# A change to a kernel

A Trainium2 kernel in raw Bass. Each change is traced through the code before it is run; then its result is given, and at the end why.

## The inputs

From the reference program:

~~~python
D_MODEL = 1024
BATCH = 1
SEQ = 256
DEPTH = 1
DEC_BATCH = 8
DEC_SEQ = 1
PAST_LEN = 1024
PAGE_SIZE = 128
N_HEADS = 8
QK_NOPE = 64
QK_ROPE = 32
QK_DIM = QK_NOPE + QK_ROPE
V_DIM = 64
Q_LORA = 384
KV_LORA = 256
ROPE_THETA = 10000.0
Q_BLOCK = 128
CONV_W = 3
CONV_DIM = 512
CHUNK = 128
GM_GROUPS = 8
GM_DIM = 512
GM_GROUP_DIM = GM_DIM // GM_GROUPS
N_EXPERTS = 64
TOP_K = 8
N_EXPERT_GROUPS = 8
TOPK_GROUPS = 4
D_EXPERT = 256
D_SHARED = 256
ROUTED_SCALE = 2.5
TOKEN_BLOCK = 128
N_BRANCH = 3
EPS = 1e-6
OFF_Q = 0
OFF_KV = OFF_Q + Q_LORA
OFF_KR = OFF_KV + KV_LORA
OFF_CB = OFF_KR + QK_ROPE
OFF_CC = OFF_CB + CONV_DIM
OFF_CH = OFF_CC + CONV_DIM
OFF_U = OFF_CH + CONV_DIM
OFF_V = OFF_U + GM_DIM
OFF_G = OFF_V + GM_DIM
IN_DIM = OFF_G + N_BRANCH * D_MODEL
kernel_name = "hybrid_mla_conv_gmlp_moe_adaln_step"
~~~

The reference program's inputs, by name, type and shape:

~~~text
x_prompt: float32 [1, 256, 1024]
x_sample: float32 [8, 1, 1024]
cache_kv_latent: float32 [1, 80, 128, 256]
cache_k_rope: float32 [1, 80, 128, 32]
state_conv: float32 [1, 8, 2, 512]
page_table: int32 [8, 8]
c_prompt: float32 [1, 1024]
c_sample: float32 [8, 1024]
w_ada: float32 [1, 1024, 6144]
b_ada: float32 [1, 6144]
g_norm_mix: float32 [1, 1024]
g_norm_ffn: float32 [1, 1024]
w_in: float32 [1, 1024, 6304]
g_q_lat: float32 [1, 384]
w_uq: float32 [1, 384, 8, 96]
g_kv_lat: float32 [1, 256]
w_uk: float32 [1, 256, 8, 64]
w_uv: float32 [1, 256, 8, 64]
g_qk_q: float32 [1, 96]
g_qk_k: float32 [1, 96]
w_br_a: float32 [1, 512, 1024]
w_conv: float32 [1, 3, 512]
w_br_b: float32 [1, 512, 1024]
g_v_ln: float32 [1, 512]
w_spatial: float32 [1, 8, 128, 128]
b_spatial: float32 [1, 8, 128]
w_br_c: float32 [1, 512, 1024]
w_out: float32 [1, 1024, 1024]
w_router: float32 [1, 1024, 64]
b_router: float32 [1, 64]
w_e_gate: float32 [1, 64, 1024, 256]
w_e_up: float32 [1, 64, 1024, 256]
w_e_down: float32 [1, 64, 256, 1024]
w_sh_gate: float32 [1, 1024, 256]
w_sh_up: float32 [1, 1024, 256]
w_sh_down: float32 [1, 256, 1024]
~~~

## The kernel

This version passes the check below. Parts that the changes do not touch are left out, as marked.

~~~python
from contextlib import ExitStack
import numpy as np
import concourse.bass as bass
from concourse import mybir
ALU = mybir.AluOpType
ACT = mybir.ActivationFunctionType
AX = mybir.AxisListType
F32 = mybir.dt.float32
I32 = mybir.dt.int32
RMAX = bass.bass_isa.ReduceOp.max
P = 128
D = 1024
DT = D // P
NP_ = 256
NS = 8
NT = NP_ + NS
NC = 1 + NS
H = 8
NOPE, ROPE = 64, 32
QK = NOPE + ROPE
QL, KL = 384, 256
QT, KT_ = QL // P, KL // P
CW = 512
CT = CW // P
NPG = 8
NPOOL = 80
E = 64
# ... lines 28 to 33 left out
SLOT = 8 * 768
NSLOT = 4
V_BADA, V_GMIX, V_GFFN, V_GQ, V_GKV, V_GV, V_CONV, V_W00, V_GQQ, V_GQK = 0, 48, 56, 64, 67, 69, 73, 85, 89, 90
NVEC = 91
T_Q, T_KV, T_CB, T_CC, T_CH, T_U, T_V = 0, 3, 5, 9, 13, 17, 21
NTILE = 25
# ... lines 40 to 52 stand in the diff
for _s, _c in STAGES:
    BASE[_s] = _n
    _n += _c
for _s in ("moe", "fgates", "fexp"):
    assert BASE[_s] % 4 == 0, (_s, BASE[_s])
# ... lines 58 to 70 left out
for _p in range(NPAIR):
# ... lines 72 to 76 left out
    for _m in range(4 if _p else 0):
        _use("C", _p - 1, _m)
    _use("T", _p)
    for _m in range(4 if _p else 0):
        _use("C", _p - 1, _m + 4)
for _m in range(8):
    _use("C", NPAIR - 1, _m)
assert _n == BASE["fgates"]
def turn(i, n, per):
# ... lines 86 to 96 stand in the diff
    return [n for n, _ in ITEMS[b]].index(name)
def arrival(b, name):
    return 16 * sum(d for _, d in ITEMS[b][:before(b, name) + 1])
def build(nc, A, O):
    with ExitStack() as ctx:
# ... lines 102 to 105 left out
        ring = sb("ring", [P, NSLOT, SLOT])
        xT = sb("xT", [P, DT, NT])
        hT = sb("hT", [P, DT, NT])
        sq = sb("sq", [P, DT, NT])
        pT = sb("pT", [P, NTILE, NT])
# ... lines 111 to 122 left out
        bsp = sb("bsp", [P, CT, P])
# ... lines 124 to 129 left out
        oaT = sb("oaT", [P, CT, NT])
        ptab = sb("ptab", [1, NS * NPG], I32)
# ... lines 132 to 135 left out
        olat = sb("olat", [P, KT_, H, NS])
# ... lines 137 to 141 left out
        scr = pT[:, 0:QT, :].rearrange("p t n -> p (t n)")[:, 0:512]
        qrp = pT[:, 0:QT, :].rearrange("p t n -> p (t n)")[:, 512:768].rearrange("p (q x) -> p q x", q=NS)
# ... lines 144 to 148 left out
        zp = sb("zp", [P, CT, 2 + NP_])
        zs = sb("zs", [P, CT, NS, 3])
        lg = sb("lg", [P, 3, E])
        ch = sb("ch", [P, 3, E])
# ... lines 153 to 160 left out
        kTf = kT[:].rearrange("p h t -> p (h t)")
        acts = kTf[:, 0:4 * NT].rearrange("p (a f t) -> p a f t", a=2, f=2)
# ... lines 163 to 170 left out
        sqf = sq[:].rearrange("p h t -> p (h t)")
# ... lines 172 to 179 left out
        orow = ksq[:, :, 0:KL]
        otmp = ksq[:, :, KL:KL + NG]
        xs = sqf[:, 0:2 * D].rearrange("p (a c) -> p a c", a=2)
        qTf = qT[:].rearrange("p h t -> p (h t)")
        xTs = qTf[:, 0:2 * D].rearrange("p (a k c) -> p a k c", a=2, k=DT)
        yrow = vtok[:].rearrange("p a c -> p (a c)")
        free_p = pT[:].rearrange("p t n -> p (t n)")[:, DT * NT:NTILE * NT]
# ... lines 187 to 190 left out
        actT = oaf[:, 2 * FE:3 * FE].rearrange("p (f c) -> p f c", f=FT)
        idw = oaf[:, 3 * FE:3 * FE + NT]
        gtm = ksq[:].rearrange("p a c -> p (a c)")[:, 0:3 * P].rearrange("p (j c) -> p j c", j=3)
        actg = kTf[:, 4 * NT:8 * NT].rearrange("p (a f t) -> p a f t", a=2, f=2)
# ... lines 195 to 200 stand in the diff
            n = int(np.prod(dims))
            ap = ring[:, b, at:at + n]
            if len(dims) == 2:
                return ap.rearrange("p (a b) -> p a b", a=dims[0])
            return ap.rearrange("p (a b c) -> p a b c", a=dims[0], b=dims[1])
        wuq = part(2, 0, QT, H * QK)
        wuk = part(2, QT * H * QK, KT_, H * NOPE)
        wuv = part(2, QT * H * QK + KT_ * H * NOPE, KT_, H * NOPE)
        wukT = part(3, 0, H, KL)[0:NOPE]
        wspT = part(3, H * KL, 8, P)
# ... lines 211 to 217 stand in the diff
        pC = ctx.enter_context(nc.psum_tensor("pC", [P, 512], F32))
        pD = ctx.enter_context(nc.psum_tensor("pD", [P, 512], F32))
        full = [sem(f"bank_full{i}") for i in range(4)]
        free = [sem(f"bank_free{i}") for i in range(4)]
        wgt = [sem(f"slot_filled{i}") for i in range(NSLOT)]
        used = [sem(f"slot_used{i}") for i in range(NSLOT)]
# ... lines 224 to 227 left out
        d_rows = sem("latent_rows")
# ... lines 229 to 235 left out
        s = {n: sem(n) for n in (
            "consts", "onecol", "csig", "csilu", "ada_mm", "ada", "sq1", "var1", "rs1", "h1", "in_done", "gsig",
# ... lines 238 to 240 left out
            "pv", "orow", "olat", "oa_s",
            "asc", "atr", "aout", "amx", "aexp", "anorm", "aPT", "oa", "z", "conv", "vcen", "sqv", "varv", "rsv", "vn", "vntok", "sg", "wsp",
            "merged", "x1", "sq2", "var2", "rs2", "h2", "lsig", "gates", "gatesT", "gsel", "gbc", "gbc_used",
# ... lines 244 to 255 left out
        def _(sp):
            sp.dma_start(cT[:], A["cT"]).then_inc(d_in, 16)
            sp.dma_start(vec[:], A["vec"]).then_inc(d_in, 16)
            sp.dma_start(xT[:], A["xT"]).then_inc(d_in, 16)
            sp.dma_start(ptab[:], A["ptab"]).then_inc(d_ptab, 16)
            def cols(w, c0, nc_):
                return w.rearrange("(k p) c -> p k c", p=P)[:, :, c0:c0 + nc_]
            def reuse(b, name):
                sp.wait_ge(used[b], before(b, name))
            def ada_item(x):
                b = ADA_SLOT[x]
                if x >= 4:
                    reuse(b, f"ada{x}")
                sp.dma_start(part(b, 0, DT, 512), cols(A["w_ada"], x * 512, 512)).then_inc(wgt[b], 16)
            for x in range(4):
                ada_item(x)
            reuse(0, "in0")
            sp.dma_start(part(0, 0, DT, 672), cols(A["w_in"], 0, 672)).then_inc(wgt[0], 16)
            for j, (b, name) in enumerate(((1, "cb"), (2, "cc"), (3, "ch"), (0, "u"), (1, "v"))):
                reuse(b, name)
                sp.dma_start(part(b, 0, DT, 512), cols(A["w_in"], 672 + j * 512, 512)).then_inc(wgt[b], 16)
            ada_item(4)
            reuse(2, "mla")
            sp.dma_start(wuq, A["w_uq"]).then_inc(wgt[2], 16)
            sp.dma_start(wuk, A["w_uk"]).then_inc(wgt[2], 16)
            sp.dma_start(wuv, A["w_uv"]).then_inc(wgt[2], 16)
            for x in range(5, 12):
                ada_item(x)
            reuse(3, "late")
            sp.dma_start(wukT, A["w_ukT"]).then_inc(wgt[3], 16)
            sp.dma_start(wspT, A["wspT"]).then_inc(wgt[3], 16)
            sp.wait_ge(d_ptab, 16)
            def page(x):
                return sp.value_load(ptab[0:1, bass.ds(x, 1)], min_val=0, max_val=NPOOL - 1)
            with sp.Fori(0, NS // 2) as i:
                for b in range(2):
                    sp.wait_ge(used[b], i + before(b, "pages"))
# ... lines 293 to 308 stand in the diff
                    sp.dma_start(part(2 + hf, y * CT * 512, CT, 512), A[f"w_br_{x}"].rearrange("(k p) c -> p k c", p=P)
                                 [:, :, hf * 512:(hf + 1) * 512]).then_inc(wgt[2 + hf], 16)
# ... lines 311 to 319 stand in the diff
            out_w(0)
            def expert(b, g, u, d, wd):
                gu = part(b, 0, DT, 2 * FE)
                sp.dma_start(gu[:, :, 0:FE], g.rearrange("(k p) c -> p k c", p=P)).then_inc(wgt[b], 16)
                sp.dma_start(gu[:, :, FE:2 * FE], u.rearrange("(k p) c -> p k c", p=P)).then_inc(wgt[b], 16)
                sp.dma_start(part(b, 2 * DT * FE, FT, D), d.rearrange("(k p) c -> p k c", p=P)).then_inc(wd, 16)
            def one(w, e):
# ... lines 327 to 337 stand in the diff
                reuse(b, "exp")
                routed(b, b)
            with sp.Fori(1, E // 4) as i:
                for b0 in (0, 2):
                    for b in (b0, b0 + 1):
                        sp.wait_ge(used[b], i * 2 + (before(b, "exp") - 1))
                        gu = part(b, 0, DT, 2 * FE)
                        for u, w in enumerate(("w_e_gate", "w_e_up")):
                            sp.dma_start(gu[:, :, u * FE:(u + 1) * FE], one(w, i * 4 + b)
                                         .rearrange("(k p) c -> p k c", p=P)).then_inc(wgt[b], 16)
                    for b in (b0, b0 + 1):
                        sp.wait_ge(used[b], i * 2 + before(b, "exp"))
                        sp.dma_start(part(b, 2 * DT * FE, FT, D), one("w_e_down", i * 4 + b)
                                     .rearrange("(k p) c -> p k c", p=P)).then_inc(wgd[b], 16)
            sp.wait_ge(s["flag"], 1)
            with sp.If(sp.value_load(flag[0:1, 0:1], min_val=0, max_val=1) >= 1):
                with sp.Fori(0, E // 4) as i:
                    for b in range(4):
                        sp.wait_ge(used[b], i + (before(b, "exp") + 2 * (E // 4)))
                        routed(b, i * 4 + b)
            sp.wait_ge(s["yout"], 1)
            sp.dma_start(O["yT"], hT[:]).then_inc(d_y, 16)
            sp.wait_ge(d_y, 16)
            sp.wait_ge(d_out, 16 * 4)
            sp.wait_ge(d_vout, 16 * 2)
        @block.gpsimd
        def _(pool):
            nc.gpsimd.memset(csig[:], 0.0).then_inc(s["consts"], 1)
            pool.dma_start(fold[:], A["fold"]).then_inc(d_fold, 16)
# ... lines 367 to 372 left out
            for t, n in ((ident, "ident"), (swapm, "swapm"), (cosT, "cosT"), (sinT, "sinT"), (mask, "mask"),
                         (bsp, "bsp"),
                         (brou, "brou"), (wrou, "w_router"), (fold2, "fold2")):
                pool.dma_start(t[:], A[n]).then_inc(d_late, 16)
            pool.dma_start(zs[:, :, :, 0:2], A["stateT"]).then_inc(d_late, 16)
            pool.wait_ge(d_late, 16 * 10)
            pool.wait_ge(wgt[3], arrival(3, "late"))
# ... lines 380 to 382 left out
            pool.dma_start(O["ckvT"], pT[:, T_KV:T_KV + KT_, :]).then_inc(d_out, 16)
# ... lines 384 to 386 left out
            for t, n in ((toki[:], "toki"), (tri, "tri"), (iota, "iota")):
                pool.dma_start(t, A[n]).then_inc(d_tabs, 16)
            pool.wait_ge(s["z"], 1)
            pool.dma_start(O["convP"], zp[:, :, NP_:NP_ + 2]).then_inc(d_out, 16)
            pool.dma_start(O["convS"], zs[:, :, :, 1:3]).then_inc(d_out, 16)
# ... lines 392 to 404 stand in the diff
            pool.wait_ge(s["h2tok"], 6)
            for j, m in enumerate((P, P, NS)):
                pool.dma_start(h2rows[j * P:j * P + m, :], h2tok[0:m, j, :]).then_inc(d_tok, 16)
            pool.wait_ge(s["pmax"], 1)
            nc.gpsimd.partition_all_reduce(pall[:], pmax[:], P, RMAX).then_inc(s["pall"], 1)
            pool.wait_ge(d_tok, 16 * 3)
            def gather(q, i):
# ... lines 412 to 416 left out
                nc.gpsimd.indirect_dma_start(
                    out=xs[:, q % 2, :], out_offset=None, in_=h2rows,
                    in_offset=bass.IndirectOffsetOnAxis(ap=idx[:, q % 2:q % 2 + 1], axis=0)).then_inc(d_x[q % 2], 16)
# ... lines 420 to 426 left out
        def _(pe):
            def enter(n, i=None, per=0):
                b, k = bank(n)
                if i is not None:
                    pe.wait_ge(free[b], i * (per // 4) + k)
                elif k:
                    pe.wait_ge(free[b], k)
                return bk[b]
            def through(n, b):
                pe.wait_ge(full[n % 4], n // 4 + 1)
                pe.sem_inc(used[b], 1)
            def mm(out, lhsT, rhs, start, stop):
                return nc.tensor.matmul(out, lhsT, rhs, start=start, stop=stop)
            def sumsq(stage, src, nt, kp=P):
                n = BASE[stage]
                t = enter(n)
# ... lines 443 to 445 left out
            def ada_item(x):
                b = ADA_SLOT[x]
                n = BASE["ada0"] + x if x < 4 else BASE[f"ada{x - x % 2}"] + x % 2
                t = enter(n)
                pe.wait_ge(wgt[b], arrival(b, f"ada{x}"))
                w = part(b, 0, DT, 512)
# ... lines 452 to 455 left out
                through(n, b)
# ... lines 457 to 476 left out
            sumsq("norm1", sq, DT)
            pe.wait_ge(s["h1"], 2)
            pe.wait_ge(wgt[0], arrival(0, "in0"))
            w = part(0, 0, DT, 672)
            for m in range(6):
                n = BASE["in0"] + m
                t = enter(n)
                for k in range(DT):
                    if m < 5:
                        last = mm(t[:, 0:NT], w[:, k, m * P:(m + 1) * P], hT[:, k, :], k == 0, k == DT - 1)
                    else:
                        last = mm(t[NOPE:QK, 0:NT], w[:, k, 640:672], hT[:, k, :], k == 0, k == DT - 1)
                last.then_inc(full[n % 4], 1)
            through(n, 0)
            for c, (b, name) in enumerate(((1, "cb"), (2, "cc"), (3, "ch"), (0, "u"), (1, "v"))):
                pe.wait_ge(wgt[b], arrival(b, name))
# ... lines 493 to 509 left out
            pe.wait_ge(wgt[2], arrival(2, "mla"))
# ... lines 511 to 538 left out
            def keys(q, js):
                b = q % 2
                pe.wait_ge(wgt[b], (q // 2) * (16 * NPG) + arrival(b, "pages"))
# ... lines 542 to 574 left out
            mm(t[:, 0:H * NS], ones[0:QK, :], sq[0:QK, 0, 0:H * NS], True, True).then_inc(full[n % 4], 1)
            pe.wait_ge(s["qsg"], 1)
            pe.wait_ge(wgt[3], arrival(3, "late"))
# ... lines 578 to 588 left out
            def scores(q):
                b = q % 2
                n = BASE[f"ksc{q}"]
                t = enter(n)
                pe.wait_ge(wgt[b], (q // 2) * (16 * NPG) + arrival(b, "pages"))
# ... lines 594 to 600 left out
            def scores_fold(q):
                n = BASE[f"ksc{q}"]
# ... lines 603 to 608 left out
            def a_scores(h):
# ... lines 610 to 612 left out
                mm(pB[:, P:3 * P], qT[0:QK, h, P:NP_], kT[0:QK, h, 0:NP_], True, True).then_inc(s["asc"], 1)
# ... lines 614 to 620 left out
            def a_values(h):
                o = 64 * (h % 2)
                pe.wait_ge(s["aPT"], h + 1)
                if h:
                    pe.wait_ge(s["oa"], h)
# ... lines 626 to 629 left out
            def gmlp(step_):
                n = BASE[step_]
                if step_ == "vmean":
                    t = enter(n)
                    for k in range(CT):
                        last = mm(t[:, 0:NT], ones[:], pT[:, T_V + k, :], k == 0, k == CT - 1)
                    last.then_inc(full[n % 4], 1)
                elif step_ == "vvar":
                    pe.wait_ge(s["sqv"], 1)
                    sumsq("vvar", vsq, CT)
                elif step_ == "vtr":
                    pe.wait_ge(s["vn"], 1)
                    for b in range(2):
                        n = BASE["vtr"] + b
                        t = enter(n)
                        for k in range(CT):
                            last = nc.tensor.transpose(t[:, k * P:(k + 1) * P], vn[:, k, b * P:(b + 1) * P], ident[:])
                        last.then_inc(full[n % 4], 1)
                else:
                    pe.wait_ge(s["wsp"], 1)
                    pe.wait_ge(s["vntok"], 2)
                    for c in range(CT):
                        n = BASE["spat"] + c
                        t = enter(n)
# ... lines 654 to 659 left out
                    through(n, 3)
# ... lines 661 to 663 left out
            pe.sem_inc(used[0], 1)
            for q in range(NS):
                a_scores(q)
                if q + 1 < NS:
                    scores(q + 1)
                    keys(q + 1, range(0, 4))
                    scores_fold(q + 1)
                a_transpose(q)
# ... lines 672 to 684 stand in the diff
                        q = 4 * g + o
                        last = mm([pC, pD][g][32 * o:32 * o + H, 0:KL], sp_[:, q, j, :], pgR[q][:, j, :],
# ... lines 687 to 693 stand in the diff
                t = enter(n)
                pe.wait_ge(s["orow"], 4 * g + 4)
                for k in range(KT_):
                    last = nc.tensor.transpose(t[:, k * P:(k + 1) * P], orow[:, g, k * P:(k + 1) * P], ident[:])
                last.then_inc(full[n % 4], 1)
            pe.wait_ge(s["olat"], 2)
            for c in range(CT):
                n = BASE["uvs"] + c
                t = enter(n)
                for o in range(2):
                    h = 2 * c + o
                    for k in range(KT_):
                        last = mm(t[o * 64:(o + 1) * 64, 0:NS], wuv[:, k, h * NOPE:(h + 1) * NOPE], olat[:, k, h, :],
# ... lines 707 to 734 stand in the diff
                                  src[b][:, k, :], k == 0, k == CT - 1)
                    last.then_inc(full[n % 4], 1)
                if m % 4 == 3:
                    through(n, 2 + hf)
            pe.wait_ge(s["merged"], DT)
            for m in range(DT):
                b = 2 + m // 4
                if m % 4 == 0:
                    pe.wait_ge(wgt[b], arrival(b, f"out{m // 4}"))
                n = BASE["out"] + m
                t = enter(n)
                for k in range(DT):
                    last = mm(t[:, 0:NT], part(b, 0, DT, 512)[:, k, (m % 4) * P:(m % 4 + 1) * P], mg[:, k, :],
                              k == 0, k == DT - 1)
                last.then_inc(full[n % 4], 1)
                if m % 4 == 3:
                    through(n, b)
            pe.wait_ge(s["sq2"], 1)
            sumsq("norm2", sq, DT)
            pe.wait_ge(s["h2"], 2)
            for j, m in enumerate((P, P, NS)):
                n = BASE["rout"] + j
                t = enter(n)
                for k in range(DT):
                    last = mm(t[0:m, 0:E], hT[:, k, j * P:j * P + m], wrou[:, k, :], k == 0, k == DT - 1)
                last.then_inc(full[n % 4], 1)
            for j, m in enumerate((P, P, NS)):
                for hf in range(2):
                    n = BASE["h2tr"] + 2 * j + hf
                    t = enter(n)
                    for k in range(4):
                        last = nc.tensor.transpose(t[0:m, k * P:(k + 1) * P], hT[:, 4 * hf + k, j * P:j * P + m], ident[:])
                    last.then_inc(full[n % 4], 1)
            def dense_up(b, n0, i):
                w = part(b, 0, DT, 2 * FE)
                for f in range(FT):
                    for u in range(2):
                        n = n0 + 2 * f + u
                        t = enter(n, i, 48)
                        for k in range(DT):
                            c0 = u * FE + f * P
                            last = mm(t[:, 0:NT], w[:, k, c0:c0 + P], hT[:, k, :], k == 0, k == DT - 1)
                        last.then_inc(full[n % 4], 1)
            def dense_down(b, n0, i, par):
                w = part(b, 2 * DT * FE, FT, D)
                for m in range(DT):
                    n = n0 + m
                    t = enter(n, i, 48)
# ... lines 783 to 789 left out
                pe.sem_inc(used[b], 1)
            pe.wait_ge(wgt[2], arrival(2, "shared"))
            dense_up(2, BASE["shgu"], None)
            pe.wait_ge(s["gates"], 1)
            pe.wait_ge(d_tabs, 16 * 3)
            n = BASE["pos"]
            t = enter(n)
            for j, m in enumerate((P, P, NS)):
                for i in range(j + 1):
                    kk = (P, P, NS)[i]
                    last = mm(t[0:m, j * E:(j + 1) * E], (ones if i < j else tri)[0:kk, 0:m], ch[0:kk, i, :],
# ... lines 801 to 803 left out
            dense_down(2, BASE["shdn"], None, 1)
            for n in range(BASE["pad"], BASE["pad"] + PAD):
                enter(n)
# ... lines 807 to 812 left out
            def gates_tr(q, i):
# ... lines 814 to 816 left out
                for j, m in enumerate((P, P, NS)):
# ... lines 818 to 828 left out
            def up(p, i):
# ... lines 830 to 832 left out
                for b in sl:
                    pe.wait_ge(wgt[b], turn(i, arrival(b, "exp") + 32 * (p // 2), 16))
# ... lines 835 to 846 left out
            def down(p, i):
# ... lines 848 to 851 left out
                for hf in range(2):
# ... lines 853 to 857 left out
                    last.then_inc(s[f"dn{hf}"], 1)
                pe.wait_ge(s["dn1"], turn(i, p + 1, 1))
                for b in sl:
                    pe.sem_inc(used[b], 1)
# ... lines 862 to 870 left out
            def pair(p, i=None):
# ... lines 872 to 879 left out
                for x in range(2):
                    pe.sem_inc(used[2 * (p % 2) + x], 1)
# ... lines 882 to 896 left out
            with pe.If(pe.value_load(flag[0:1, 0:1], min_val=0, max_val=1) >= 1):
# ... lines 898 to 906 left out
                with pe.Fori(0, E // 4) as i:
                    for b in range(4):
                        par = b % 2
                        n0 = BASE["fexp"] + 12 * b
                        pe.wait_ge(wgt[b], i * 32 + (arrival(b, "exp") + 32 * (E // 4)))
# ... lines 912 to 918 left out
        def _(act):
            chain = [0]
            def link(ins):
                chain[0] += 1
                ins.then_inc(c_act, 1)
                act.wait_ge(c_act, chain[0])
            def fulls(n):
                b, k = bank(n)
                act.wait_ge(full[b], k + 1)
                return bk[b]
            act.wait_ge(d_in, 16 * 3)
            act.wait_ge(s["consts"], 1)
            nc.scalar.activation(csig[:, :, 0:NC], cT[:], ACT.Sigmoid).then_inc(s["csig"], 1)
            nc.scalar.activation(sq[:], xT[:], ACT.Square).then_inc(s["sq1"], 1)
# ... lines 933 to 942 left out
            for m in range(5):
                n = BASE["in0"] + m
                t = fulls(n)
                nc.scalar.activation(pT[:, m, :], t[:, 0:NT], ACT.Copy).then_inc(free[n % 4], 1)
# ... lines 947 to 953 left out
            nc.scalar.activation(sq[:, 0:QT + KT_, :], pT[:, T_Q:T_Q + QT + KT_, :], ACT.Square).then_inc(s["sqq"], 1)
            for j in range(20):
                n = BASE["in1"] + j
                t = fulls(n)
                nc.scalar.activation(pT[:, T_CB + j, :], t[:, 0:NT], ACT.Copy).then_inc(free[n % 4], 1)
# ... lines 959 to 967 left out
            for h in range(H):
                n = BASE["q"] + h
                t = fulls(n)
# ... lines 971 to 974 left out
            for h in range(H):
                n = BASE["k"] + h
                t = fulls(n)
# ... lines 978 to 983 left out
            nc.scalar.activation(sq[0:QK, :, :], kT[0:QK, :, :], ACT.Square).then_inc(s["sqh"], 1)
            ada_rows((10, 11))
            for b in range(2):
                n = BASE["v"] + b
                t = fulls(n)
# ... lines 989 to 991 left out
            def squares(q, js):
                for j in js:
                    n = BASE[f"know{q}"] + j if q or j < 4 else BASE["know0b"] + j - 4
                    t = fulls(n)
# ... lines 996 to 1005 left out
            nc.scalar.activation(pT[0:QK, T_CC:T_CC + H, :], qT[0:QK, :, :], ACT.Square).then_inc(s["sqh"], 1)
# ... lines 1007 to 1010 left out
            def score_rows(q):
                n = BASE[f"ksc{q}"]
                t = fulls(n)
# ... lines 1014 to 1017 left out
            for q in range(NS):
# ... lines 1019 to 1029 left out
                if h:
                    act.wait_ge(s["aout"], h)
                nc.scalar.activation(aPT, pC[:, 0:3 * P], ACT.Copy).then_inc(s["aPT"], 1)
                if q + 1 < NS:
                    squares(q + 1, (4, 5, 6, 7))
# ... lines 1035 to 1047 stand in the diff
                        nc.scalar.activation(vntok[:, b, :], t[:], ACT.Copy).then_inc(s["vntok"], 1)
                        act.wait_ge(s["vntok"], b + 1)
# ... lines 1050 to 1058 stand in the diff
                    nc.scalar.activation(orow[32 * o:32 * o + H, g, :], [pC, pD][g][32 * o:32 * o + H, 0:KL], ACT.Copy
                                         ).then_inc(s["orow"], 1)
            for c in range(CT):
                n = BASE["uvs"] + c
                t = fulls(n)
# ... lines 1064 to 1078 stand in the diff
            nc.scalar.activation(rstd[:], rstd[:], ACT.Sqrt).then_inc(s["rs2"], 1)
            for j, m in enumerate((P, P, NS)):
                n = BASE["rout"] + j
                t = fulls(n)
                nc.scalar.activation(lg[0:m, j, :], t[0:m, 0:E], ACT.Sigmoid).then_inc(s["lsig"], 1)
                act.wait_ge(s["lsig"], j + 1)
                act.sem_inc(free[n % 4], 1)
            for j, m in enumerate((P, P, NS)):
                for hf in range(2):
                    n = BASE["h2tr"] + 2 * j + hf
                    t = fulls(n)
                    nc.scalar.activation(h2tok[0:m, j, hf * 512:(hf + 1) * 512], t[0:m, :], ACT.Copy
                                         ).then_inc(s["h2tok"], 1)
                    act.wait_ge(s["h2tok"], 2 * j + hf + 1)
# ... lines 1093 to 1106 left out
            silu(BASE["shgu"], 1, None, 0)
            for n in range(BASE["pad"], BASE["pad"] + PAD):
# ... lines 1109 to 1116 left out
            def tokens_e(q, i):
                for hf in range(2):
                    n = USE["X", q, hf]
                    empty(n, i, xTs[:, q % 2, 4 * hf:4 * hf + 4, :], bk[n % 4][:].rearrange("p (k c) -> p k c", k=4))
# ... lines 1121 to 1141 left out
            with act.If(act.value_load(flag[0:1, 0:1], min_val=0, max_val=1) >= 1):
                n = BASE["fgates"]
                t = fulls(n)
# ... lines 1145 to 1154 left out
        def _(dve):
            chain = [0, c_dve]
            def link(ins):
                chain[0] += 1
                ins.then_inc(chain[1], 1)
                dve.wait_ge(chain[1], chain[0])
            def fulls(n):
                b, k = bank(n)
                dve.wait_ge(full[b], k + 1)
                return bk[b]
# ... lines 1165 to 1171 left out
            def rows(ap, k):
# ... lines 1173 to 1192 left out
            def modulate(dst, j, rs, done):
# ... lines 1194 to 1200 left out
                V.tensor_tensor(dst[:, :, NP_:NT], dst[:, :, NP_:NT], ada[:, j, :, 1:NC], ALU.add).then_inc(done, 1)
# ... lines 1202 to 1235 left out
            V.tensor_copy(kT[R, :, :], rows(krT[R, 1, :], H)).then_inc(s["kfull"], 1)
# ... lines 1237 to 1246 left out
            def page_sums(q, js):
                for j in js:
                    dve.wait_ge(s["ksq"], NPG * q + j + 1)
                    V.tensor_reduce(out=kss[:, q, j, :], in_=ksq[:, j % 2, :].rearrange("p (h d) -> p h d", h=H),
                                    op=ALU.add, axis=AX.X).then_inc(s["ksq_used"], 1)
            def head_var(stage, x):
                n = BASE[stage]
                t = fulls(n)
                link(V.tensor_scalar(hinv[:, x, :], t[0:H, 0:NT], 1.0 / QK, EPS, ALU.mult, ALU.add))
# ... lines 1256 to 1258 left out
            def head_norm(stage, dst, g):
                for h in range(H):
                    n = BASE[stage] + h
                    t = fulls(n)
# ... lines 1263 to 1273 left out
            link(V.tensor_tensor(sq[0:QK, 0, 0:H * NS].rearrange("p (h s) -> p h s", h=H), qT[0:QK, :, NP_:NT],
# ... lines 1275 to 1282 left out
            t = fulls(n)
# ... lines 1284 to 1286 left out
            t = fulls(n)
# ... lines 1288 to 1293 left out
            def conv(k):
                out = pT[:, T_CC:T_CC + CT, :]
                w = [vec[:, V_CONV + j * CT + k:V_CONV + j * CT + k + 1] for j in range(3)]
                V.tensor_scalar(out[:, k, 0:NP_], zp[:, k, 0:NP_], w[0], None, ALU.mult)
                link(V.tensor_scalar(out[:, k, NP_:NT], zs[:, k, :, 0], w[0], None, ALU.mult))
                for j in (1, 2):
                    V.scalar_tensor_tensor(out=out[:, k, 0:NP_], in0=zp[:, k, j:j + NP_], scalar=w[j],
                                           in1=out[:, k, 0:NP_], op0=ALU.mult, op1=ALU.add)
                    link(V.scalar_tensor_tensor(out=out[:, k, NP_:NT], in0=zs[:, k, :, j], scalar=w[j],
                                                in1=out[:, k, NP_:NT], op0=ALU.mult, op1=ALU.add))
                link(V.tensor_tensor(pT[:, T_CB + k, :], pT[:, T_CB + k, :], out[:, k], ALU.mult))
            def rotary_squares(q):
                b = q % 2
                dve.wait_ge(wgt[b], (q // 2) * (16 * NPG) + arrival(b, "pages"))
# ... lines 1308 to 1310 left out
                link(V.tensor_reduce(out=krss[:, q, :], in_=krsq, op=ALU.add, axis=AX.X))
            rotary_squares(0)
            for q in range(NS):
# ... lines 1314 to 1316 left out
                dve.wait_ge(s["asc"], h + 1)
                link(V.tensor_tensor(am, pB[:, 0:3 * P], mask[:], ALU.add))
# ... lines 1319 to 1327 left out
                V.tensor_scalar(aP[:, 0:P], aP[:, 0:P], arc[:, 0:1], None, ALU.mult)
                V.tensor_scalar(aP[:, P:3 * P], aP[:, P:3 * P], arc[:, 1:2], None, ALU.mult).then_inc(s["anorm"], 1)
                if q + 1 < NS:
                    page_sums(q + 1, range(2, NPG))
# ... lines 1332 to 1346 stand in the diff
                    for k in range(CT):
                        last = V.scalar_tensor_tensor(out=vn[:, k, :], in0=vn[:, k, :],
                                                      scalar=vec[:, V_GV + k:V_GV + k + 1], in1=rstd[:],
# ... lines 1350 to 1356 stand in the diff
                        link(V.tensor_tensor(big[:, c, 0:NP_].rearrange("p (b t) -> p b t", b=2),
                                             t[:, 0:NP_].rearrange("p (b t) -> p b t", b=2), rows(bsp[:, c, :], 2), ALU.add))
                        dve.sem_inc(free[n % 4], 1)
                        link(V.tensor_scalar(big[:, c, NP_:NT], vn[:, c, NP_:NT], vec[:, V_W00 + c:V_W00 + c + 1],
                                             bsp[:, c, 0:1], ALU.mult, ALU.add))
                    link(V.tensor_tensor(pT[:, T_U:T_U + CT, :], pT[:, T_U:T_U + CT, :], big[:, 0:CT, :], ALU.mult))
                    dve.sem_inc(s["sg"], 1)
# ... lines 1364 to 1366 left out
            link(V.tensor_tensor(kssp, kssp, lanes(krss[:].rearrange("p q j -> p (q j)"), H), ALU.add))
            link(V.tensor_scalar(kss, kss, 1.0 / QK, EPS, ALU.mult, ALU.add))
# ... lines 1369 to 1378 left out
            for q in range(NS):
                last = V.tensor_tensor(ssc[:, q], ssc[:, q], rows(samx[:, q], NPG), ALU.subtract)
# ... lines 1381 to 1383 left out
            link(V.tensor_reduce(out=ssum, in_=sp_.rearrange("p q j h -> p q h j"), op=ALU.add, axis=AX.X))
# ... lines 1385 to 1387 left out
            link(V.tensor_tensor(stot, pB[:, 0:NG].rearrange("p (q h) -> p q h", q=NS), eself, ALU.add))
            link(V.reciprocal(stot, stot))
            for k in range(KT_):
                last = V.tensor_tensor(otmp[:, k].rearrange("p (q h) -> p q h", q=NS), eself,
                                       lanes(pT[:, T_KV + k, NP_:NT], H), ALU.mult)
            link(last)
            for g in range(2):
                n = BASE["otr"] + g
                t = fulls(n)
                for k in range(KT_):
                    ot = otmp[:, k, g * 4 * H:(g + 1) * 4 * H].rearrange("p (q h) -> p q h", q=4)
                    link(V.tensor_tensor(ot, ot, t[:, k * P:(k + 1) * P].rearrange("p (q x) -> p q x", q=4)[:, :, 0:H],
                                         ALU.add))
                    link(V.tensor_tensor(olat[:, k, :, 4 * g:4 * g + 4].rearrange("p h q -> p q h"), ot,
                                         stot[:, 4 * g:4 * g + 4], ALU.mult))
                dve.sem_inc(free[n % 4], 1)
# ... lines 1404 to 1417 stand in the diff
                                       in1=xT[:, m, 0:NP_], op0=ALU.mult, op1=ALU.add)
                link(V.tensor_tensor(sq[:, 7, 0:NS], ps[:, NP_:NT], ada[:, j, m, 1:NC], ALU.mult))
                link(V.tensor_tensor(dst[:, m, NP_:NT], sq[:, 7, 0:NS], xT[:, m, NP_:NT], ALU.add))
            for m in range(DT):
                n = BASE["out"] + m
                t = fulls(n)
# ... lines 1424 to 1426 left out
            inv_var("norm2", D, rstd[:])
            dve.sem_inc(s["var2"], 1)
            modulate(hT, 3, s["rs2"], s["h2"])
            dve.wait_ge(s["lsig"], 3)
            for j, m in enumerate((P, P, NS)):
                link(V.tensor_tensor(ch[0:m, j], lg[0:m, j], brou[0:m], ALU.add))
                for g in range(8):
                    last = V.max(top[0:m, j, g, :], ch[0:m, j, g * 8:(g + 1) * 8])
                link(last)
                link(V.tensor_tensor(gsc[0:m, j, 0:8], top[0:m, j, :, 0], top[0:m, j, :, 1], ALU.add))
# ... lines 1437 to 1443 left out
                g3 = lanes(gms[0:m, j, 0:8], 8)
                c3 = ch[0:m, j].rearrange("p (g e) -> p g e", g=8)
                m3 = cm[0:m, j].rearrange("p (g e) -> p g e", g=8)
                link(V.tensor_tensor(m3, c3, g3, ALU.add))
                link(V.max(gtop[0:m, j], cm[0:m, j]))
                link(V.match_replace(out=ch[0:m, j], in_to_replace=gtop[0:m, j], in_values=cm[0:m, j],
                                     imm_value=-3 * BIG))
                link(V.tensor_scalar(ch[0:m, j], ch[0:m, j], -3 * BIG, None, ALU.is_equal))
                link(V.tensor_tensor(lg[0:m, j], lg[0:m, j], ch[0:m, j], ALU.mult))
                link(V.tensor_reduce(out=wsum[0:m, j:j + 1], in_=lg[0:m, j], op=ALU.add, axis=AX.X))
                link(V.reciprocal(wsum[0:m, j:j + 1], wsum[0:m, j:j + 1]))
                link(V.tensor_scalar(lg[0:m, j], lg[0:m, j], wsum[0:m, j:j + 1], ROUTED, ALU.mult, ALU.mult))
            dve.sem_inc(s["gates"], 1)
            for f in range(FT):
                n = BASE["shgu"] + 2 * f + 1
                t = fulls(n)
# ... lines 1460 to 1464 left out
            n = BASE["pos"]
            t = fulls(n)
            for j, m in enumerate((P, P, NS)):
                link(V.tensor_tensor(posm[0:m, j], t[0:m, j * E:(j + 1) * E], ch[0:m, j], ALU.mult))
# ... lines 1469 to 1472 left out
            at = [0, None, c_dve]
            def step(ins):
                at[0] += 1
                ins.then_inc(c_dve, 1)
                dve.wait_ge(c_dve, at[0] if at[1] is None else at[1] + at[0])
            def build_gates(q, i):
                e = 2 * q if i is None else i * 8 + 2 * q
                for x in range(2):
                    for j, m in enumerate((P, P, NS)):
                        last = V.tensor_scalar(gtm[0:m, j, CAP * x:CAP * (x + 1)], iota[0:m, :],
                                               posm[0:m, j, bass.ds(e + x, 1)], lg[0:m, j, bass.ds(e + x, 1)],
# ... lines 1484 to 1491 left out
            def add(q, i, ms):
                for m in ms:
                    n = USE["C", q, m]
                    dve.wait_ge(full[n % 4], turn(i, n // 4 + 1, 3))
                    V.tensor_tensor(yacc[:, m, :], yacc[:, m, :], bk[n % 4][:, 0:NT], ALU.add).then_inc(free[n % 4], 1)
# ... lines 1497 to 1574 left out
def _constants():
    pos = np.concatenate([np.arange(NP_), np.full(NS, NPG * P)]).astype(np.float32)
# ... lines 1577 to 1599 left out
def kernel(**inputs):
# ... lines 1601 to 1635 left out
    A = {k: nc.dram_tensor(f"in_{k}", v.shape, mybir.dt.from_np(v.dtype), kind="ExternalInput").ap()
# ... lines 1637 to 1650 left out
~~~

## The check

Each version is built for the chip and then run in the instruction-level simulator with its race detector on. The run must end, and the outputs must be finite and agree with the reference within bounds. A version can fail by a data race, a semaphore race, a deadlock, NaN or inf, wrong values, a read of memory that it has not written, or a refusal by the build. The simulator fills memory that was never written with NaN and refuses most reads of bytes that still belong to an earlier tile. The race detector takes semaphore waits and drains, with what follows from them, as order. Queue order serves between TensorE's matmuls and transposes, except in the row-tile case below; on another engine it does not order a compute instruction's write after an earlier compute instruction's read, whatever the distance. It also counts as data races, when nothing orders them, two engines on one PSUM bank and 32-partition quadrant, reads included; two matmuls from different row tiles of one tiling mode into one bank and quadrant; and two Pool instructions in which different Q7 cores both read or both write the same 16 partitions, the cores being counted from each operand's start partition. A wait on an engine's compute instruction covers its earlier compute instructions. Most reads of SBUF or PSUM bytes last written under another tensor's name are refused, padding included.

## Change 1, to the kernel above

~~~diff
--- before.py
+++ after.py
@@ -40,13 +40,15 @@
 PAD = 3
 KNOW = []
 for _q in range(NS):
-    KNOW += ([(f"ksc{_q + 1}", 1), (f"know{_q + 1}", NPG)] if _q + 1 < NS else []) + {1: [("vmean", 1)], 3: [("vvar", 1)], 4: [("vtr", 2)], 5: [("spat", 4)]}.get(_q, [])
+    KNOW += ([(f"ksc{_q + 1}", 1), (f"know{_q + 1}", NPG)] if _q + 1 < NS else []) + {0: [("vmean", 1)], 1: [("vvar", 1)], 2: [("vtr", 2)], 3: [("spat", 4)]}.get(_q, [])
+BRANCH = []
+for _m in range(DT):
+    BRANCH += ([(f"bg{_m + 2}", 3)] if _m + 2 < DT else []) + [(f"bo{_m}", 3)]
 STAGES = [("ada0", 4), ("norm1", 1), ("in0", 6), ("in1", 20), ("cqn", 1), ("kvn", 1), ("krs", 1), ("ada4", 2),
           ("q", 8), ("ada6", 2), ("k", 8), ("ada8", 2), ("ada10", 2), ("v", 2), ("qswap", 8), ("ksum", 1),
           ("know0", NPG // 2), ("kinv", 8), ("qsum", 1), ("know0b", NPG // 2), ("qinv", 8), ("self", 1), ("qlat", 1),
           ("ksc0", 1)] + KNOW + [
-          ("otr", 2), ("uvs", 4),
-          ("br", 48), ("out", 8), ("norm2", 1), ("rout", 3), ("h2tr", 6), ("shgu", 4), ("pos", 1), ("shdn", 8), ("pad", PAD),
+          ("bg0", 3), ("bg1", 3), ("otr", 2), ("uvs", 4)] + BRANCH + [("out", 8), ("norm2", 1), ("rout", 3), ("h2tr", 6), ("shgu", 4), ("pos", 1), ("shdn", 8), ("pad", PAD),
           ("moe", 8 + 12 * (E // 2 - 3) + 11 + 9 + 8), ("fgates", 4), ("fexp", 12 * E)]
 BASE = {}
 _n = 0
@@ -86,11 +88,11 @@
     return n if i is None else i * (4 * per) + n
 PAGES = [("pages", NPG)] * 4
 ITEMS = [[(n, 1) for n in ("ada0", "in0", "u", "ada5", "ada8", "ada10")] + PAGES
-         + [("rows1", 0), ("g0", 3), ("g2", 3), ("exp", 2)],
+         + [("rows0", 0), ("g1", 3), ("g3", 3), ("exp", 2)],
          [(n, 1) for n in ("ada1", "cb", "v", "ada6", "ada9", "ada11")] + PAGES
-         + [("rows2", 2 * NPG), ("g1", 3), ("g3", 3), ("exp", 2)],
+         + [("rows1", 3 * NPG), ("g2", 3), ("exp", 2)],
          [("ada2", 1), ("cc", 1), ("mla", 3), ("br0", 3), ("out0", 1), ("shared", 3), ("exp", 2)],
-         [(n, 1) for n in ("ada3", "ch", "ada4", "ada7")] + [("late", 2), ("rows0", 0), ("br1", 3), ("out1", 1),
+         [(n, 1) for n in ("ada3", "ch", "ada4", "ada7")] + [("late", 2), ("g0", 3), ("br1", 3), ("out1", 1),
                                                            ("exp", 2)]]
 ADA_SLOT = (0, 1, 2, 3, 3, 0, 1, 3, 0, 1, 0, 1)
 def before(b, name):
@@ -195,6 +197,7 @@
         vn = pT[:, T_V:T_V + CT, :]
         vsq = pT[:, T_CH:T_CH + CT, :]
         vntok = vsq.rearrange("p k t -> p (k t)")[:, 0:2 * CW].rearrange("p (b c) -> p b c", b=2)
+        gs = [pT[:, T_CC:T_CC + 3, :], pT[:, T_CC + 3:T_CC + 6, :], sq[:, 0:3, :]]
         mg = qT
         yacc = pT[:, 0:DT, :]
         def part(b, at, *dims):
@@ -211,7 +214,8 @@
         PGW = (KT_ + 1) * P + ROPE
         pgT = [part(b, 0, NPG, PGW) for b in range(2)]
         RS = NPG * KL
-        pgR = [part((3, 0, 1)[q // 3], (q % 3) * RS, NPG, KL) for q in range(NS)]
+        pgR = [part(q // 3, (q % 3) * RS, NPG, KL) for q in range(6)]
+        pgR += [qTf[:, 0:RS].rearrange("p (j c) -> p j c", j=NPG), kTf[:, 0:RS].rearrange("p (j c) -> p j c", j=NPG)]
         bk = [ctx.enter_context(nc.psum_tensor(f"bank{i}", [P, 512], F32)) for i in range(4)]
         pA = ctx.enter_context(nc.psum_tensor("pA", [P, 512], F32))
         pB = ctx.enter_context(nc.psum_tensor("pB", [P, 512], F32))
@@ -293,16 +297,17 @@
                     for j in range(NPG):
                         sp.dma_start(pgT[b][:, j], A["poolT"][bass.ds(page(i * (2 * NPG) + (b * NPG + j)), 1)]
                                      .rearrange("o p c -> (o p) c")).then_inc(wgt[b], 16)
-            reuse(1, "rows2")
-            for x in range(2 * NPG):
-                sp.dma_start(ring[:, 1, x * KL:(x + 1) * KL], A["poolR"][bass.ds(page(6 * NPG + x), 1)]
-                             .rearrange("o r c -> (o r) c")).then_inc(wgt[1], 16)
             def gates_w(x):
-                b = x % 2
+                b = (3, 0, 1, 0)[x]
                 reuse(b, f"g{x}")
                 for y in range(3):
                     sp.dma_start(part(b, y * DT * 256, DT, 256), cols(A["w_in"], GATE0 + y * D + x * 256, 256)
                                  ).then_inc(wgt[b], 16)
+            gates_w(0)
+            reuse(1, "rows1")
+            for x in range(3 * NPG):
+                sp.dma_start(ring[:, 1, x * KL:(x + 1) * KL], A["poolR"][bass.ds(page(3 * NPG + x), 1)]
+                             .rearrange("o r c -> (o r) c")).then_inc(wgt[1], 16)
             def branch_w(hf):
                 reuse(2 + hf, f"br{hf}")
                 for y, x in enumerate("abc"):
@@ -311,9 +316,8 @@
             def out_w(hf):
                 reuse(2 + hf, f"out{hf}")
                 sp.dma_start(part(2 + hf, 0, DT, 512), cols(A["w_out"], hf * 512, 512)).then_inc(wgt[2 + hf], 16)
-            gates_w(0)
+            gates_w(1)
             branch_w(0)
-            gates_w(1)
             branch_w(1)
             gates_w(2)
             gates_w(3)
@@ -327,11 +331,11 @@
                 return A[w][bass.ds(e, 1)].rearrange("o r c -> (o r) c")
             def routed(b, e):
                 expert(b, *(A[w][e] if isinstance(e, int) else one(w, e) for w in ("w_e_gate", "w_e_up", "w_e_down")), wgd[b])
+            reuse(1, "exp")
+            routed(1, 1)
             reuse(0, "exp")
             routed(0, 0)
             out_w(1)
-            reuse(1, "exp")
-            routed(1, 1)
             reuse(2, "shared")
             expert(2, A["w_sh_gate"], A["w_sh_up"], A["w_sh_down"], wgt[2])
             for b in (3, 2):
@@ -392,13 +396,14 @@
             pool.wait_ge(s["vn"], 1)
             pool.dma_start(O["vnP"], vn[:, :, P:NP_]).then_inc(d_vout, 16)
             pool.dma_start(O["vnS"], vn[:, :, NP_:NT]).then_inc(d_vout, 16)
-            for r, b in enumerate((3, 0)):
-                pool.wait_ge(used[b], before(b, f"rows{r}"))
-                for x in range(3 * NPG):
-                    at = r * 3 * NPG + x
-                    pg = pool.value_load(ptab[0:1, at:at + 1], min_val=0, max_val=NPOOL - 1)
-                    pool.dma_start(ring[:, b, x * KL:(x + 1) * KL], A["poolR"][bass.ds(pg, 1)]
-                                   .rearrange("o r c -> (o r) c")).then_inc(d_rows, 16)
+            for at in [*range(3 * NPG), *range(6 * NPG, 8 * NPG)]:
+                if at == 0:
+                    pool.wait_ge(used[0], before(0, "rows0"))
+                if at == 6 * NPG:
+                    pool.wait_ge(s["asc"], H)
+                pg = pool.value_load(ptab[0:1, at:at + 1], min_val=0, max_val=NPOOL - 1)
+                pool.dma_start(pgR[at // NPG][:, at % NPG, :], A["poolR"][bass.ds(pg, 1)]
+                               .rearrange("o r c -> (o r) c")).then_inc(d_rows, 16)
             pool.wait_ge(s["smx"], 1)
             nc.gpsimd.partition_all_reduce(samx.rearrange("p q h -> p (q h)"), smx.rearrange("p q h -> p (q h)"), P, RMAX
                                            ).then_inc(s["allmx"], 1)
@@ -672,13 +677,28 @@
                 if q + 1 < NS:
                     keys(q + 1, range(4, NPG))
                 a_values(q)
-                for step_ in {1: ("vmean",), 3: ("vvar",), 4: ("vtr",), 5: ("spat",)}.get(q, ()):
+                for step_ in {0: ("vmean",), 1: ("vvar",), 2: ("vtr",), 3: ("spat",)}.get(q, ()):
                     gmlp(step_)
+            def gates(m):
+                x = m // 2
+                b = (3, 0, 1, 0)[x]
+                pe.wait_ge(wgt[b], arrival(b, f"g{x}"))
+                for y in range(3):
+                    n = BASE[f"bg{m}"] + y
+                    t = enter(n)
+                    for k in range(DT):
+                        last = mm(t[:, 0:NT], part(b, y * DT * 256, DT, 256)[:, k, (m % 2) * P:(m % 2 + 1) * P],
+                                  hT[:, k, :], k == 0, k == DT - 1)
+                    last.then_inc(full[n % 4], 1)
+                if m % 2:
+                    through(n, b)
+            gates(0)
+            gates(1)
             pe.wait_ge(s["psumd"], 1)
             mm(pB[:, 0:NS * H], ones[:], ssum.rearrange("p q h -> p (q h)"), True, True).then_inc(s["tot_mm"], 1)
             pe.wait_ge(s["oa"], H)
-            pe.wait_ge(d_rows, 16 * 6 * NPG)
-            pe.wait_ge(wgt[1], arrival(1, "rows2"))
+            pe.wait_ge(d_rows, 16 * 5 * NPG)
+            pe.wait_ge(wgt[1], arrival(1, "rows1"))
             for g in range(2):
                 for j in range(NPG):
                     for o in range(4):
@@ -687,7 +707,7 @@
                                   j == 0, j == NPG - 1)
                 last.then_inc(s["pv"], 1)
             pe.wait_ge(s["pv"], 2)
-            for b in (3, 0, 1):
+            for b in (0, 1):
                 pe.sem_inc(used[b], 1)
             for g in range(2):
                 n = BASE["otr"] + g
@@ -707,28 +727,19 @@
                                   k == 0, k == KT_ - 1)
                 last.then_inc(full[n % 4], 1)
             through(n, 2)
-            pe.wait_ge(s["oa"], H)
-            pe.wait_ge(s["oa_s"], CT)
             pe.wait_ge(s["conv"], 1)
             pe.wait_ge(s["sg"], 1)
             src = [oaT[:, :, :], pT[:, T_CB:T_CB + CT, :], pT[:, T_U:T_U + CT, :]]
             for m in range(DT):
-                gb, hf = m // 2 % 2, m // 4
-                if m % 2 == 0:
-                    pe.wait_ge(wgt[gb], arrival(gb, f"g{m // 2}"))
+                if m + 2 < DT:
+                    gates(m + 2)
+                if m == 0:
+                    pe.wait_ge(s["oa_s"], CT)
+                hf = m // 4
                 if m % 4 == 0:
                     pe.wait_ge(wgt[2 + hf], arrival(2 + hf, f"br{hf}"))
                 for b in range(3):
-                    n = BASE["br"] + 6 * m + b
-                    t = enter(n)
-                    for k in range(DT):
-                        last = mm(t[:, 0:NT], part(gb, b * DT * 256, DT, 256)[:, k, (m % 2) * P:(m % 2 + 1) * P],
-                                  hT[:, k, :], k == 0, k == DT - 1)
-                    last.then_inc(full[n % 4], 1)
-                if m % 2:
-                    through(n, gb)
-                for b in range(3):
-                    n = BASE["br"] + 6 * m + 3 + b
+                    n = BASE[f"bo{m}"] + b
                     t = enter(n)
                     for k in range(CT):
                         last = mm(t[:, 0:NT], part(2 + hf, b * CT * 512, CT, 512)[:, k, (m % 4) * P:(m % 4 + 1) * P],
@@ -1035,13 +1046,13 @@
                 act.wait_ge(s["aout"], h + 1)
                 o = 64 * (h % 2)
                 nc.scalar.activation(oaT[o:o + 64, h // 2, 0:NP_], pD[o:o + 64, 0:NP_], ACT.Copy).then_inc(s["oa"], 1)
-                if q == 2:
+                if q == 0:
                     act.wait_ge(s["vcen"], 1)
                     nc.scalar.activation(vsq, vn, ACT.Square).then_inc(s["sqv"], 1)
-                if q == 3:
+                if q == 1:
                     act.wait_ge(s["varv"], 1)
                     nc.scalar.activation(rstd[:], rstd[:], ACT.Sqrt).then_inc(s["rsv"], 1)
-                if q == 4:
+                if q == 2:
                     for b in range(2):
                         n = BASE["vtr"] + b
                         t = fulls(n)
@@ -1050,9 +1061,21 @@
                         act.sem_inc(free[n % 4], 1)
             act.wait_ge(s["kss"], 1)
             nc.scalar.activation(kss, kss, ACT.Sqrt).then_inc(s["rstds"], 1)
+            def gate_sigmoids(m):
+                for b in range(3):
+                    n = BASE[f"bg{m}"] + b
+                    t = fulls(n)
+                    if m >= 3:
+                        act.wait_ge(s["merged"], m - 2)
+                    nc.scalar.activation(gs[m % 3][:, b, :], t[:, 0:NT], ACT.Sigmoid).then_inc(s["gsig"], 1)
+                    act.wait_ge(s["gsig"], 3 * m + b + 1)
+                    act.sem_inc(free[n % 4], 1)
+            act.wait_ge(s["sg"], 1)
+            gate_sigmoids(0)
             act.wait_ge(s["ssub"], 1)
             nc.scalar.activation(sp_, ssc, ACT.Exp).then_inc(s["pexp"], 1)
             nc.scalar.activation(eself, ssub, ACT.Exp).then_inc(s["pexp"], 1)
+            gate_sigmoids(1)
             for g in range(2):
                 act.wait_ge(s["pv"], g + 1)
                 for o in range(4):
@@ -1064,15 +1087,9 @@
                 nc.scalar.activation(oaT[:, c, NP_:NT], t[:, 0:NS], ACT.Copy).then_inc(s["oa_s"], 1)
                 act.wait_ge(s["oa_s"], c + 1)
                 act.sem_inc(free[n % 4], 1)
-            for m in range(DT):
-                for b in range(3):
-                    n = BASE["br"] + 6 * m + b
-                    t = fulls(n)
-                    if m >= 2:
-                        act.wait_ge(s["merged"], m - 1)
-                    nc.scalar.activation(sq[:, 3 * (m % 2) + b, :], t[:, 0:NT], ACT.Sigmoid).then_inc(s["gsig"], 1)
-                    act.wait_ge(s["gsig"], 3 * m + b + 1)
-                    act.sem_inc(free[n % 4], 1)
+            act.wait_ge(s["olat"], 2)
+            for m in range(2, DT):
+                gate_sigmoids(m)
             act.wait_ge(s["x1"], 1)
             nc.scalar.activation(sq[:], xT[:], ACT.Square).then_inc(s["sq2"], 1)
             act.wait_ge(s["var2"], 1)
@@ -1332,15 +1349,16 @@
                 dve.wait_ge(s["anorm"], h + 1)
                 if q < CT:
                     conv(q)
-                if q == 1:
+                if q == 0:
                     n = BASE["vmean"]
                     t = fulls(n)
                     link(V.tensor_scalar(rstd[:], t[:, 0:NT], 1.0 / CW, None, ALU.mult))
                     dve.sem_inc(free[n % 4], 1)
                     link(V.tensor_tensor(vn, vn, rows(rstd[:], CT), ALU.subtract))
                     dve.sem_inc(s["vcen"], 1)
-                if q == 3:
+                if q == CT - 1:
                     dve.sem_inc(s["conv"], 1)
+                if q == 1:
                     inv_var("vvar", CW, rstd[:])
                     dve.sem_inc(s["varv"], 1)
                     dve.wait_ge(s["rsv"], 1)
@@ -1350,7 +1368,7 @@
                                                       op0=ALU.mult, op1=ALU.mult)
                     link(last)
                     dve.sem_inc(s["vn"], 1)
-                if q == 5:
+                if q == 4:
                     for c in range(CT):
                         n = BASE["spat"] + c
                         t = fulls(n)
@@ -1404,14 +1422,14 @@
                 dve.sem_inc(s["olat"], 1)
             for m in range(DT):
                 for b in range(3):
-                    n = BASE["br"] + 6 * m + 3 + b
+                    n = BASE[f"bo{m}"] + b
                     t = fulls(n)
                     dve.wait_ge(s["gsig"], 3 * m + b + 1)
-                    gs = sq[:, 3 * (m % 2):3 * (m % 2) + 3, :]
-                    link(V.tensor_tensor(gs[:, b, :], t[:, 0:NT], gs[:, b, :], ALU.mult))
+                    g = gs[m % 3]
+                    link(V.tensor_tensor(g[:, b, :], t[:, 0:NT], g[:, b, :], ALU.mult))
                     dve.sem_inc(free[n % 4], 1)
-                link(V.tensor_tensor(gs[:, 0, :], gs[:, 0, :], gs[:, 1, :], ALU.add))
-                link(V.tensor_tensor(mg[:, m, :], gs[:, 0, :], gs[:, 2, :], ALU.add))
+                link(V.tensor_tensor(g[:, 0, :], g[:, 0, :], g[:, 1, :], ALU.add))
+                link(V.tensor_tensor(mg[:, m, :], g[:, 0, :], g[:, 2, :], ALU.add))
                 dve.sem_inc(s["merged"], 1)
             def residual(dst, ps, j, m):
                 V.scalar_tensor_tensor(out=dst[:, m, 0:NP_], in0=ps[:, 0:NP_], scalar=ada[:, j, m, 0:1],
~~~

### Trace

1. The hunks, in the diff's order.
- KNOW: vmean, vvar, vtr and spat move from q = 1, 3, 4, 5 to q = 0, 1, 2, 3. BRANCH interleaves bg and bo stages.
- ITEMS: slots 0, 1 and 3 get new orders (rows0/g1/g3, rows1/g2, g0).
- `gs`: three gate buffers, in pT tiles 9-11, pT tiles 12-14 and sq 0-2.
- `pgR`: q = 6 and 7 move into qT and kT.
- SP: gates_w uses slots 3, 0, 1, 0; rows1 carries 24 pages; routed(1,1) comes earlier.
- Pool: 24 pages after `used[0]`, 16 more after `asc` reaches 8, all on d_rows.
- PE: gmlp at q = 0..3; `gates(m)` runs two tiles ahead; new d_rows total; slot 3 is not released after pv.
- ACT: square, root and vntok copies at q = 0, 1, 2; `gate_sigmoids`.
- DVE: vmean at q = 0, vvar at q = 1, spat at `q == 4`; merging uses gs[m % 3].

2. Stage totals. BRANCH holds 6 bg groups and 8 bo groups, so 42 banks' worth, plus bg0 and bg1 for 6, giving the old 48. KNOW keeps its total. The `% 4` assertions on moe, fgates and fexp therefore see the same bases.

3. Slot counts. `before(0,"rows0")` is 6+4 = 10, g1 is 11, g3 is 12, exp is 13. For slot 1, rows1 is 10, g2 is 11, exp is 12. For slot 3, g0 is 5, br1 is 6, out1 is 7, exp is 8. PE releases slots 0 and 1 after pv. `through(n, b)` in gates(1), gates(3), gates(5), gates(7) releases slots 3, 0, 1, 0. The counts agree.

4. Rows. RS = 8*256 = 2048, and three fill 6144 = SLOT exactly. qT and kT hold 8*264 = 2112 per partition, above 2048. Pool issues 24+16 = 40 DMAs = 5*NPG, matching `16 * 5 * NPG`. Page index 3*NPG+x covers q = 3, 4, 5. Could q = 6's rows land in qT while it is still read? `pool.wait_ge(s["asc"], H)` follows the last a_scores, and waiting on it covers PE's earlier matmuls. mg is written into qT only after bo0 is full, which PE issues after pv. That closes for the printed readers.

5. gs aliases. gs[1] occupies tiles 12-14, overlapping conv output tile 12 and vntok in 13-16. ACT waits on `sg`, which DVE increments after conv and after consuming spat, so PE's vntok reads have ended. gs[2] in sq overlaps kss and ssc; `act.wait_ge(s["olat"], 2)` comes after both. Reuse at m >= 3 waits `merged` >= m-2, the release of the same buffer.

6. The gmlp schedule: is each producer paired with a consumer that can reach it?
- vmean: PE at q = 0, DVE at `q == 0`. ACT then waits vcen, which DVE gives in that trip.
- vvar: PE at q = 1 waits sqv from ACT q = 0; DVE consumes at `q == 1`, ACT supplies rsv in the same trip.
- vtr: PE at q = 2 waits vn from DVE q = 1; ACT copies and frees at q = 2.
- spat: PE at q = 3, while DVE consumes under `if q == 4`. This pair is offset by one trip; the old code had 5 and 5.

7. Banks at spat. PE issues four stages, BASE["spat"]+0..3, one in each of the four rotating banks. KNOW places `ksc5` directly after them, so n(ksc5) = BASE["spat"]+4, the same bank as spat c = 0. `enter(n)` executes `pe.wait_ge(free[b], k)`; the earlier uses of a bank must all have been freed. The only printed release of a spat bank is DVE's `dve.sem_inc(free[n % 4], 1)` in the `q == 4` block.

8. Trip q = 4 on PE: `a_scores(4)` uses pB and needs no rotating bank, so asc reaches 5. Next comes `scores(5)`, which calls `t = enter(n)` for ksc5 and stops until DVE frees spat c = 0. `keys(5, range(0, 4))`, the transposes and `a_values(4)` all stand behind it on the PE queue.

9. Trip q = 4 on DVE: can it reach the spat block first? It passes `dve.wait_ge(s["asc"], h + 1)` and works on am. Before the block stands `if q + 1 < NS: page_sums(q + 1, range(2, NPG))`. Its first wait is `dve.wait_ge(s["ksq"], NPG * q + j + 1)` with q = 5, j = 2, hence 43. The conditionals with `q == 4` come after it, as does `conv(q)`.

10. Who raises ksq to 43? ACT's `squares(5, js)` waits `fulls` on know5+j, and the matching matmuls are PE's `keys(5, ...)`. Those follow scores(5) in PE program order. TensorE completes matmuls in program order by the Trainium skill's tensor engine page, and the blocked wait is in PE's own stream anyway. In trip q = 3, squares and page_sums handled only q = 4's keys, so ksq is at most 8*5 = 40. The `aPT` path cannot help either, since a_transpose(4) is also behind scores(5).

11. The cycle is therefore PE at enter(ksc5) → DVE's spat release → DVE's wait for ksq 43 → ACT squares(5) → PE keys(5). Could the omitted PE lines in spat change it? They hold the spat matmuls and their signal; a release by them would let the bank be overwritten before DVE reads it, and the printed consumer already supplies its own increment.

12. Later stages, briefly: ACT's gate_sigmoids(0) before ssub, and gates(1) before tot_mm, form no loop, since ssub needs only smx and Pool. Those points are not reached.

13. Weighing: slots, row counts and aliases close on the printed lines. The one-trip offset of spat's consumer, with all four banks held, leaves PE, DVE and ACT waiting on each other on every schedule, before any later code runs. The forecast is a hang in trip q = 4.

Verdict before the run: it deadlocks (chance of passing: 4 in 100).

### Result

The version deadlocked.

~~~text
DeadlockException: Deadlock detected!
simulate(): machine quiescent with 16 timeline(s) still parked — deadlock:
  core 0 I-2590: parked on SemWait { wait: SyncWait { sync_type: semaphore, id: 105, ant_name: Some("bank_free1"), wait_mode: sem_ge_imm, wait_value: Some(35), wait_reg: None }, receive_overhead_ns: 12 }
  core 0 I-4938: parked on SemWait { wait: SyncWait { sync_type: semaphore, id: 101, ant_name: Some("bank_full1"), wait_mode: sem_ge_imm, wait_value: Some(36), wait_reg: None }, receive_overhead_ns: 4 }
  core 0 I-6007: parked on SemWait { wait: SyncWait { sync_type: semaphore, id: 172, ant_name: Some("ksq"), wait_mode: sem_ge_imm, wait_value: Some(41), wait_reg: None }, receive_overhead_ns: 7 }
  core 0 I-7713: parked on SemWait { wait: SyncWait { sync_type: semaphore, id: 113, ant_name: Some("slot_used1"), wait_mode: sem_ge_reg, wait_value: None, wait_reg: Some("SP_tmp_101") }, receive_overhead_ns: 0 }
[cut]
~~~

## Trying a fix

Steps 7 to 11 found this cycle. "bank_free1" 35 is PE's `enter` for ksc5, stage 141; "bank_full1" 36 is ACT awaiting it; "ksq" 41 is page 0 of q = 5, likely a left-out `page_sums`, not 43. DVE must consume spat in trip 3.

~~~diff
--- before.py
+++ after.py
@@ -1369,5 +1369,5 @@
                     link(last)
                     dve.sem_inc(s["vn"], 1)
-                if q == 4:
+                if q == 3:
                     for c in range(CT):
                         n = BASE["spat"] + c
~~~

In trip 3 DVE has nothing of q = 5 to await, so it frees stages 137 to 140 without needing PE to enter ksc5. `conv(3)` and its link stand ahead of the block, so an overlap of `big` with the conv output stays ordered. Stage totals and slot counts stay as they are. The risks are where left-out `big` lies, and a fault in the later row, gate or merge code that the hang hid. A pass is likelier than not. Chance of passing: 80 in 100.

The patched version passed the check.

The pass confirms that spat's consumer in trip 3 removes the cycle, and that no second fault showed behind the hang in the simulator; the patched version was not run on a chip. The patch cures the fault and adds no wait. It gives up only the one-trip distance between PE's spat matmuls and their consumer, and keeps the earlier schedule. The try's source for `ksq` 41 and the place of `big` rest on left-out lines. The try's "DVE must consume spat in trip 3" is too strong: moving PE's spat call and its place in KNOW to q = 4, beside DVE's block, would also remove this cycle.

## Why change 1 failed

The deciding rule comes from the code: a wait whose only increment lies behind it in a cycle is never met. Before the change, PE's spat stages, their place in KNOW and the DVE block all stood at q = 5, so DVE could drain the banks without anything of the next trip. A chip would hang too; the Trainium skill's page on debugging hangs names unsatisfiable semaphore waits as a cause.

The trace in hindsight. Steps 7 to 11 decided it, with the right cause. Step 11, "DVE's wait for ksq 43", misplaces the stop: DVE is parked at 41, likely in an earlier `page_sums(5, ...)` among left-out lines. Step 9's 43 is right for the printed `range(2, NPG)` call, which DVE does not reach. Step 11's "ACT squares(5)" holds as a link of the cycle, but ACT does not get that far: it is parked on the fill of `ksc5`, likely in `score_rows(5)`. Step 10's ceiling of 40 for ksq stands.

Step 12's "ssub needs only smx and Pool" rested on left-out lines, as did step 11's view of the omitted spat lines. The patched version's pass shows no second failure in the slot counts, aliases or gate order in the simulator.

To carry over. When a stage is moved to another trip of a loop that several engines unroll, check that its consumer moved to the same trip. If it did not, list what the consumer waits for before it frees the banks, and whether the producer must first re-enter one of those banks.
